# A change to a kernel

A Trainium2 kernel in Tile. Each change is traced through the code before it is run; then its result is given, and at the end why.

## The inputs

From the reference program:

~~~python
D_MODEL = 1024
BATCH = 1
SEQ = 256
DEPTH = 2
SSM_WIDTH = D_MODEL // 4
SSM_GROUP = 16
SSM_GROUPS = SSM_WIDTH // SSM_GROUP
SSM_STATE = 64
HEAD_DIM = 64
DSA_HEADS = (3 * D_MODEL // 8) // HEAD_DIM
DSA_WIDTH = DSA_HEADS * HEAD_DIM
DSA_LATENT = 2 * HEAD_DIM
IDX_HEADS = 4
IDX_DIM = 64
TOPK_MAX = 256
FOX_HEADS = (3 * D_MODEL // 8) // HEAD_DIM
FOX_WIDTH = FOX_HEADS * HEAD_DIM
REL_BUCKETS = 32
REL_MAX_EXACT = 16
REL_MAX_DIST = 128
FFN_HIDDEN = 2816
BLOCK_Q = 128
EPS = 1e-6
NEG = -1e30
IN_SPLITS = (SSM_WIDTH, DSA_WIDTH, DSA_LATENT, IDX_HEADS * IDX_DIM, IDX_DIM, IDX_HEADS,
             FOX_WIDTH, FOX_WIDTH, FOX_WIDTH, FOX_HEADS, D_MODEL, D_MODEL, D_MODEL)
IN_WIDTH = sum(IN_SPLITS)
kernel_name = 'hybrid_s5_dsa_fox_gated_block'
~~~

The reference program's inputs, by name, type and shape:

~~~text
x: float32 [1, 256, 1024]
ffn1_norm: float32 [2, 1024]
ffn1_w_gate: float32 [2, 1024, 2816]
ffn1_w_up: float32 [2, 1024, 2816]
ffn1_w_down: float32 [2, 2816, 1024]
mix_norm: float32 [2, 1024]
w_in: float32 [2, 1024, 5322]
ssm_lambda_re: float32 [2, 16, 64]
ssm_lambda_im: float32 [2, 16, 64]
ssm_log_dt: float32 [2, 16]
ssm_b_re: float32 [2, 16, 64, 16]
ssm_b_im: float32 [2, 16, 64, 16]
ssm_c_re: float32 [2, 16, 16, 64]
ssm_c_im: float32 [2, 16, 16, 64]
ssm_d: float32 [2, 256]
ssm_w_glu: float32 [2, 256, 512]
dsa_kv_norm: float32 [2, 128]
dsa_w_uk: float32 [2, 128, 64]
dsa_w_uv: float32 [2, 128, 64]
rel_bias: float32 [32, 6]
fox_b_f: float32 [2, 6]
w_branch_ssm: float32 [2, 256, 1024]
w_branch_dsa: float32 [2, 384, 1024]
w_branch_fox: float32 [2, 384, 1024]
w_out: float32 [2, 1024, 1024]
ffn2_norm: float32 [2, 1024]
ffn2_w_gate: float32 [2, 1024, 2816]
ffn2_w_up: float32 [2, 1024, 2816]
ffn2_w_down: float32 [2, 2816, 1024]
final_norm: float32 [1024]
~~~

## The kernel

This version passes the check below. Parts that the changes do not touch are left out, as marked.

~~~python
import math
from contextlib import ExitStack
import numpy as np
import concourse.bass as bass
import concourse.tile as tile
from concourse import mybir
F32 = mybir.dt.float32
F32R = mybir.dt.float32r
I32 = mybir.dt.int32
AF = mybir.ActivationFunctionType
OP = mybir.AluOpType
AX = mybir.AxisListType
PSUM = bass.MemoryType.PSUM
DRAM = bass.MemoryType.DRAM
P = 128
T = 256
D = 1024
KT = D // P
F = 2816
FK = F // P
L = 2
H = 6
HD = 64
TOPK = 64
NEG = -1e30
EPS = 1e-6
MAGIC = 12582912.0
U0, QB0, X0, QC0, V0, G0 = 0, 256, 640, 1092, 1860, 2250
CKV, QI, KI, WI, XW = 0, 128, 384, 448, 452
FC, VW = 384, 390
C_FFN1, C_MIX, C_FFN2, C_KV, C_D, C_LRE, C_LIM, C_DT, C_N = 0, 16, 32, 48, 50, 54, 70, 86, 102
ORDER = [("gate", "dsa", 0), ("gate", "dsa", 1), ("gate", "fox", 0), ("gate", "fox", 1), ("gate", "ssm", 0),
         ("branch", "dsa", 0), ("branch", "fox", 0), ("gate", "ssm", 1),
         ("glu", "ssm", 0), ("branch", "dsa", 1), ("branch", "ssm", 0), ("branch", "fox", 1), ("branch", "ssm", 1)]
GATE = {"ssm": 0, "dsa": 1, "fox": 2}
BRANCH_K = {"ssm": 2, "dsa": 3, "fox": 3}
RAW_BUFS = 4
HI_AHEAD = 4
LO_AHEAD = 3
HI_FORCE = 2
LO_FORCE = 1
LATENCY = 0.2
SAME = 0.13
TICK = 1.5
FEED = 0.3
BACKLOG = 1.5
PREP = 0.0
EAGER = 0.0
PACE = 20.0
ST_BUFS = 3
SPILL = 1.0, 1.5
def f_chunks():
    return [(c, min(512, F - c)) for c in range(0, F, 512)]
def plan(a):
    units = []
    def add(w, k0, nk, c0, n):
        k = k0
        while k < k0 + nk:
            m = min(2 if len(units) > 1 else 1, k0 + nk - k)
            units.append((w[k * P:(k + m) * P, c0:c0 + n].rearrange("(k p) c -> p k c", p=P), m, n))
            k += m
    def ffn(l, which):
        wg, wu, wd = (a[f"{which}_w_{n}"][l] for n in ("gate", "up", "down"))
        for i, (c0, n) in enumerate(f_chunks()):
            order = [(wg, 0), (wu, 0), (wg, 4), (wu, 4)] if i == 0 else [(wg, 0), (wg, 4), (wu, 0), (wu, 4)]
            for w, k0 in order:
                add(w, k0, 4, c0, n)
        for d in range(2):
            for k0 in range(0, FK, 4):
                add(wd, k0, min(4, FK - k0), d * 512, 512)
    def mix(l):
        w = a["w_in"][l]
# ... lines 73 to 94 left out
class Clock:
    def __init__(self):
        self.t = dict.fromkeys(("pe", "dve", "act", "pool", "dma"), 0.0)
        self.done = {}
    def ready(self, ap, eng=None):
        t, by = self.done.get(ap.tensor.name, (0.0, eng))
        return t + (SAME if by == eng else LATENCY)
    def put(self, eng, cost, outs, ins):
        start = max([self.t[eng]] + [self.ready(x, eng) for x in ins])
        self.t[eng] = start + cost
        for x in outs:
            self.done[x.tensor.name] = start + cost + (1.8 if eng == "dma" else 0), eng
    def after(self, eng, t):
        self.t[eng] = max(self.t[eng], t)
    def late(self, eng, cost, out, src):
        self.t[eng] += 1.0
        self.done[out.tensor.name] = max(self.t[eng], self.ready(src)) + cost + 1.8, "dma"
    @staticmethod
    def cost(eng, op, out, aps, kw):
# ... lines 114 to 116 left out
        if eng == "pe":
            if op == "transpose":
                return 0.107
            return (4 if aps[1].dtype == F32 else 1) * max(n / 2380, out.shape[0] / 1200)
        scalars = sum(x.shape[1:] == (1,) or list(x.shape[1:]) == [1] for x in aps[2:])
        if eng == "act":
            return 0.05 + n / 1200 + 0.045 * scalars + (0.13 if "accum_out" in kw else 0)
# ... lines 124 to 132 left out
    def __init__(self, eng, name, clock):
        self.eng, self.name, self.clock = eng, name, clock
# ... lines 135 to 154 left out
    def __init__(self, nc, clock):
        self.tensor = Engine(nc.tensor, "pe", clock)
        self.vector = Engine(nc.vector, "dve", clock)
        self.scalar = Engine(nc.scalar, "act", clock)
        self.gpsimd = Engine(nc.gpsimd, "pool", clock)
        self.sync = Engine(nc.sync, "sp", clock)
BANK = "bank"
class Trunk:
    def __init__(self, ctx, tc, a, out):
# ... lines 164 to 167 left out
        pool = lambda **kw: ctx.enter_context(tc.tile_pool(**kw))
# ... lines 169 to 178 left out
        self.bg, self.wait, self.rank, self.due, self.backlog = [], {}, {}, {}, {}
        self.spill = False
        self.units = plan(a)
        self.raw, self.split_tiles, self.freed = {}, {}, {}
        self.n_dma = self.n_hi = self.n_lo = self.n_used = 0
    def bank_free(self):
        return self.tcount - 3 not in self.tlive
    def talloc(self):
        i = self.tcount
        assert self.bank_free(), "a scratch bank is still held"
        self.tcount += 1
        t = self.tp.tile([P, 512], F32, tag="t", name="ps_t")
        self.tlive[i] = t
        return i, t
    def bank(self):
        yield BANK
        return self.talloc()
    def tfree(self, i):
        del self.tlive[i]
    def spawn(self, gen, rank=0, backlog=BACKLOG):
        self.rank[gen] = rank
        self.wait[gen] = None
        self.due[gen], self.backlog[gen] = math.inf, backlog
        self.bg.append(gen)
        return gen
    def urgency(self, g):
        return self.rank[g] if self.clock.t["pe"] < self.due[g] else 0
    def step(self, g):
        self.now = g
        try:
            self.wait[g] = next(g)
        except StopIteration:
            self.bg.remove(g)
    def blocked(self, g):
        w = self.wait[g]
        if w is BANK:
            return not self.bank_free()
        return not w() if callable(w) else w in self.bg
    def when(self, g):
        w = self.wait[g]
        return self.clock.ready(w) if isinstance(w, bass.AP) else 0.0
    def feed(self):
        now, ready = self.clock.t["pe"] + FEED, self.clock.ready
        while self.n_hi < min(self.n_used + HI_AHEAD, self.n_dma) and ready(self.raw[self.n_hi]) <= now:
            self.feed_hi(self.n_hi + 1)
        while self.n_lo < min(self.n_used + LO_AHEAD, self.n_hi) and ready(self.split_tiles[self.n_lo]) <= now:
            self.feed_lo(self.n_lo + 1)
    def tick(self):
        t = self.clock.t
        now = t["pe"]
        while t["pe"] < now + TICK:
            self.feed()
            for g in sorted(self.bg, key=self.urgency):
                if not self.blocked(g) and self.when(g) <= t["pe"] + EAGER and max(t["dve"], t["act"]) <= now + self.backlog[g]:
                    self.step(g)
                    break
            else:
                return
    def finish(self, *gens):
        while any(g in self.bg for g in gens):
            left = [g for g in gens if g in self.bg and not self.blocked(g)]
            left += [g for g in self.bg if g not in gens and not self.blocked(g)]
            assert left, "no generator can go on"
            self.step(min(left, key=lambda g: (g not in gens, self.when(g))))
    def feed_dma(self, upto):
        while self.n_dma < min(upto, len(self.units)):
            ap, nk, n = self.units[self.n_dma]
            t = self.rawp.tile([P, 2, 512], F32, tag="raw", name="raw")
            self.clock.after("dma", self.freed.get(self.n_dma - RAW_BUFS, 0.0))
            self.nc.sync.dma_start(t[:, :nk, :n], ap)
            self.raw[self.n_dma] = t
            self.n_dma += 1
    def feed_hi(self, upto):
        while self.n_hi < min(upto, len(self.units)):
            i = self.n_hi
            _, nk, n = self.units[i]
            self.feed_dma(i + 1)
            hi = self.piecep.tile([P, 2, 512], F32R, tag="hi", name="hi", bufs=HI_AHEAD + 1)
            self.nc.scalar.activation(hi[:, :nk, :n], self.raw[i][:, :nk, :n], AF.Copy)
            self.split_tiles[i] = hi
            self.n_hi += 1
    def feed_lo(self, upto):
        nc = self.nc
        while self.n_lo < min(upto, len(self.units)):
# ... lines 263 to 266 left out
            lo = self.piecep.tile([P, 2, 512], F32R, tag="lo", name="lo", bufs=LO_AHEAD + 1)
# ... lines 268 to 288 left out
    def acc(self, n=2):
        return [self.accp.tile([P, 512], F32, tag="acc", name="ps_acc") for _ in range(n)]
    def mm_tok(self, ps, xs, k0, nk, n, first, last):
        mm = self.nc.tensor.matmul
        for k, hi, lo in self.weights(nk, n):
            k += k0
            xh, xl = xs(k)
            for t in range(2):
                c = slice(t * P, t * P + P)
                mm(ps[t][:, :n], xh[:, c], hi, start=k == first, stop=False)
                mm(ps[t][:, :n], xh[:, c], lo, start=False, stop=False)
                mm(ps[t][:, :n], xl[:, c], hi, start=False, stop=k == last)
                if t == 0:
                    self.tick()
    def mm_col(self, ps, xs, k0, nk, n, first, last):
        mm = self.nc.tensor.matmul
        for k, hi, lo in self.weights(nk, n):
            k += k0
            xh, xl = xs(k)
            for i in range(n // P):
                c = slice(i * P, i * P + P)
                o = ps[i // 2][:, (i % 2) * T:(i % 2) * T + T]
                mm(o, hi[:, c], xh, start=k == first and i % 2 == 0, stop=False, skip_group_check=True)
                mm(o, hi[:, c], xl, start=False, stop=False, skip_group_check=True)
                mm(o, lo[:, c], xh, start=False, stop=k == last, skip_group_check=True)
                if i == 1:
                    self.tick()
    def hx(self, k):
        hi, lo = self.hT[k // 4]
        return hi[:, k % 4], lo[:, k % 4]
    def ts(self, o, i, s1, s2=None, op0=OP.mult, op1=None, eng=None):
        eng = eng or self.nc.vector
        if op1 is None:
            eng.tensor_scalar(o, i, s1, None, op0=op0)
        else:
            eng.tensor_scalar(o, i, s1, s2, op0=op0, op1=op1)
    def scale_rows(self, o, i, s):
        if self.clock.t["act"] < self.clock.t["dve"]:
            self.nc.scalar.activation(o, i, AF.Copy, scale=s)
        else:
            self.ts(o, i, s)
    def copy(self, o, i):
        if self.clock.t["act"] < self.clock.t["dve"]:
            self.nc.scalar.activation(o, i, AF.Copy)
        else:
            self.nc.vector.tensor_copy(o, i)
    def rsqrt(self, y, v, between=None):
        w = v.shape[1]
        m = self.small.tile([P, 2], F32, tag="rsqm", name="rsqm")[:, :w]
        t = self.small.tile([P, 2], F32, tag="rsqt", name="rsqt")[:, :w]
        self.ts(y.bitcast(I32), v.bitcast(I32), -0.5, 1597463007.0, OP.mult, OP.add)
        self.ts(m, v, -0.5)
        c = [slice(i, i + 1) for i in range(w)]
        for n in range(3):
            if n == 2 and between:
                between()
            for i in c:
                self.ts(t[:, i], y[:, i], y[:, i], m[:, i], OP.mult, OP.mult)
            for i in c:
                self.ts(y[:, i], t[:, i], 1.5, y[:, i], OP.add, OP.mult)
    def poly(self, q, z, coefs):
        self.ts(q, z, coefs[0])
        for i, c in enumerate(coefs[1:]):
            self.nc.vector.scalar_tensor_tensor(q, q, float(c), z, op0=OP.add, op1=OP.mult)
            if i % 3 == 2:
                yield
    def exp(self, o, x, tmp):
        nf, r, q = tmp
        stt = self.nc.vector.scalar_tensor_tensor
        self.ts(r, x, -87.0, 88.0, OP.max, OP.min)
        self.ts(nf, r, 1.4426950408889634, MAGIC, OP.mult, OP.add)
        self.ts(nf, nf, MAGIC, None, OP.subtract)
        yield
        stt(r, nf, -0.693359375, r, op0=OP.mult, op1=OP.add)
        stt(r, nf, 2.12194440e-4, r, op0=OP.mult, op1=OP.add)
        yield from self.poly(q, r, [1 / 40320, 1 / 5040, 1 / 720, 1 / 120, 1 / 24, 1 / 6, 0.5, 1.0])
        self.ts(nf.bitcast(I32), nf, 127.0, 8388608.0, OP.add, OP.mult)
        stt(o, q, 1.0, nf, op0=OP.add, op1=OP.mult)
        yield
    def sincos(self, s, c, x, tmp):
        nf, r, z, q = tmp
        stt, tt = self.nc.vector.scalar_tensor_tensor, self.nc.vector.tensor_tensor
        self.ts(nf, x, 1 / math.pi, MAGIC, OP.mult, OP.add)
        self.ts(nf, nf, MAGIC, None, OP.subtract)
        yield
        stt(r, nf, -3.140625, x, op0=OP.mult, op1=OP.add)
        stt(r, nf, -9.67025756835938e-4, r, op0=OP.mult, op1=OP.add)
        stt(r, nf, -6.277114152908325e-7, r, op0=OP.mult, op1=OP.add)
        yield
        self.ts(q, nf, 0.5, MAGIC, OP.mult, OP.add)
        self.ts(q, q, MAGIC, 2.0, OP.subtract, OP.mult)
        tt(nf, nf, q, op=OP.subtract)
        yield
        tt(nf, nf, nf, op=OP.mult)
        self.ts(nf, nf, -2.0, 1.0, OP.mult, OP.add)
        tt(z, r, r, op=OP.mult)
        yield
        f = math.factorial
        yield from self.poly(q, z, [1 / f(13), -1 / f(11), 1 / f(9), -1 / f(7), 1 / f(5), -1 / f(3)])
        stt(s, q, 1.0, r, op0=OP.add, op1=OP.mult)
        tt(s, s, nf, op=OP.mult)
        yield
        yield from self.poly(q, z, [-1 / f(14), 1 / f(12), -1 / f(10), 1 / f(8), -1 / f(6), 1 / f(4), -0.5])
        stt(c, q, 1.0, nf, op0=OP.add, op1=OP.mult)
        yield
    def squares(self, src, ch, ss, ts=(0, 1)):
        for t in ts:
            j = self.small.tile([P, 512], F32, tag="junk", name="junk", bufs=1)
            self.nc.scalar.activation(j, src[:, t, ch * 512:ch * 512 + 512], AF.Square, accum_out=ss[:, t, ch:ch + 1])
        if ch == 0:
            self.ts(ss[:, :, 0], ss[:, :, 0], 1.0 / D, EPS, OP.mult, OP.add)
    def rstd_of(self, ss):
        v = self.small.tile([P, 2], F32, tag="var", name="var")
        r = self.small.tile([P, 2], F32, tag="rstd", name="rstd")
        self.nc.vector.scalar_tensor_tensor(v, ss[:, :, 1], 1.0 / D, ss[:, :, 0], op0=OP.mult, op1=OP.add)
        self.rsqrt(r, v)
        return r
    def norm_T(self, src, gcol, hT):
# ... lines 407 to 409 left out
        for b in range(2):
            i, ps = yield from self.bank()
            for j in range(2):
                k = 2 * b + j
                for t in range(2):
                    nc.tensor.transpose(ps[:, j * T + t * P:j * T + t * P + P], src[:, t, k * P:k * P + P], self.ident)
            yield ps
            if gcol is None:
                h, lw = hi[:, 2 * b:2 * b + 2], lo[:, 2 * b:2 * b + 2]
                p3 = ps.rearrange("p (k t) -> p k t", k=2)
# ... lines 420 to 430 left out
    def new_hT(self, ch):
        return tuple(self.hpool.tile([P, 4, T], F32R, tag=f"h{ch}{n}", name=f"h{ch}{n}") for n in "hl")
    def chunk_done(self, ps, ch, scale, nxt):
# ... lines 434 to 440 left out
        self.squares(x, ch, self.ss)
        if nxt is None:
            for t in range(2):
                c = slice(ch * 512, ch * 512 + 512)
                nc.vector.tensor_tensor(self.y[:, t, c], x[:, t, c], self.fn[:, c], op=OP.mult)
            return None
        self.nexthT[ch] = self.new_hT(ch)
        return self.spawn(self.norm_T(x[:, :, ch * 512:ch * 512 + 512], nxt + 4 * ch, self.nexthT[ch]), -1)
    def last_chunk(self, ps, xs):
        nc, x, y = self.nc, self.x, self.y
        mm = nc.tensor.matmul
        tiles = list(self.weights(4, 512))
        for t in range(2):
            c = slice(t * P, t * P + P)
            for k, hi, lo in tiles:
                xh, xl = xs(FK - 4 + k)
                mm(ps[t], xh[:, c], hi, start=False, stop=False)
                mm(ps[t], xh[:, c], lo, start=False, stop=False)
                mm(ps[t], xl[:, c], hi, start=False, stop=k == 3)
        o = self.out.rearrange("b (t p) d -> p (b t) d", p=P)
        h = slice(512, D)
        c1, c2 = slice(0, 384), slice(384, D)
        def add(t):
            nc.vector.scalar_tensor_tensor(x[:, t, h], ps[t], 0.5, x[:, t, h], op0=OP.mult, op1=OP.add)
            self.squares(x, 1, self.ss, (t,))
        add(0)
        for t in range(2):
            nc.vector.tensor_tensor(y[:, t, h], x[:, t, h], self.fn[:, h], op=OP.mult)
            v = self.small.tile([P, 2], F32, tag="var", name="var")[:, :1]
            r = self.small.tile([P, 2], F32, tag="rstd", name="rstd")[:, :1]
            nc.vector.scalar_tensor_tensor(v, self.ss[:, t, 1:2], 1.0 / D, self.ss[:, t, 0:1], op0=OP.mult, op1=OP.add)
            self.rsqrt(r, v, (lambda: add(1)) if t == 0 else None)
            nc.scalar.activation(y[:, t, c1], y[:, t, c1], AF.Copy, scale=r)
            nc.scalar.dma_start(o[:, t, c1], y[:, t, c1])
            self.ts(y[:, t, c2], y[:, t, c2], r)
            nc.sync.dma_start(o[:, t, c2], y[:, t, c2])
    def new_ss(self):
        self.ss = self.small.tile([P, 2, 2], F32, tag="ss", name="ss")
        self.nexthT = [None, None]
    def ffn(self, nxt):
        nc, tc = self.nc, self.tc
# ... lines 482 to 484 left out
        with tc.tile_pool(name="ffn", bufs=1) as pool:
            ath = pool.tile([P, FK, T], F32R, name="ath")
            atl = pool.tile([P, FK, T], F32R, name="atl")
            rstd = None
            pend = None
            def up_T(act, k0, nk):
                yield act
                for b in range(0, nk, 2):
                    i, ps = yield from self.bank()
                    for j in range(2):
                        for t in range(2):
# ... lines 496 to 503 left out
            for ci, (c0, n) in enumerate(f_chunks()):
# ... lines 505 to 522 left out
                s = pool.tile([P, 2, 512], F32, tag="s", name="s")
                act = pool.tile([P, 2, 512], F32, tag="act", name="act", bufs=2)
# ... lines 525 to 537 left out
                pend = self.spawn(up_T(act, c0 // P, n // P), -1)
            ax = lambda k: (ath[:, k], atl[:, k])
            gens = []
            for d in range(2):
                ps = self.acc()
                last = nxt is None and d == 1
                for k0 in range(0, FK - 4 if last else FK, 2):
                    if d == 0 and k0 + 2 > FK - 2:
# ... lines 546 to 552 left out
    def mix(self, l, nxt):
# ... lines 554 to 558 left out
        with tc.tile_pool(name="mix", bufs=1) as pool:
            self.mp = pool
            self.wuk = pool.tile([P, P], F32, name="wuk")
            self.wuv = pool.tile([P, HD], F32, name="wuv")
            self.bf = pool.tile([P, H], F32, name="bf")
# ... lines 564 to 568 left out
            px = self.acc()
            self.mm_tok(px, self.hx, 0, 4, XW, 0, 7)
            pu = self.acc(1)
            self.mm_col(pu, self.hx, 0, 4, 256, 0, 7)
            self.finish(*self.h_gens)
            rstd = self.rstd_of(ss)
            rhalf = pool.tile([P, 2], F32, name="rhalf")
            self.ts(rhalf, rstd, 0.5)
            diag = pool.tile([P, 2, P], F32, tag="kd", name="diag")
            for t in range(2):
                self.ts(diag[:, t], self.ident, rstd[:, t:t + 1])
            self.mm_tok(px, self.hx, 4, 4, XW, 0, 7)
            i, ps = self.talloc()
            nc.tensor.matmul(ps[:, :T], self.ones, diag.rearrange("p t q -> p (t q)"), start=True, stop=True)
            rb = pool.tile([P, 384], F32, tag="bm", name="rb")[:, :T]
            rb8 = pool.tile([P, 384], F32, tag="fm", name="rb8")[:, :T]
            nc.vector.tensor_copy(rb, ps[:, :T])
            self.ts(rb8, rb, 0.125)
            self.tfree(i)
            xs = pool.tile([P, 2, XW], F32, tag="bl1", name="xs")
            for t in range(2):
                nc.scalar.activation(xs[:, t], px[t][:, :XW], AF.Copy, scale=rstd[:, t:t + 1])
            self.mm_col(pu, self.hx, 4, 4, 256, 0, 7)
            uT = pool.tile([P, 2, T], F32, tag="hh", name="uT", bufs=2)
            self.scaled(uT, [pu[0]], rb, 2)
            gen_x = self.spawn(self.indexer(l, xs), 2)
            gen_s = self.spawn(self.ssm(l, uT), 4)
            vs = pool.tile([P, 2, VW], F32, name="vs")
            pv = self.acc()
            for k0 in (0, 4):
                self.mm_tok(pv, self.hx, k0, 4, VW, 0, 7)
            for t in range(2):
                nc.scalar.activation(vs[:, t], pv[t][:, :VW], AF.Copy, scale=rstd[:, t:t + 1])
            gen_g = self.spawn(self.forget(l, vs), 1)
            qbT = pool.tile([P, 3, T], F32, name="qbT")
            pq = self.acc()
            for k0 in (0, 4):
                self.mm_col(pq, self.hx, k0, 4, 384, 0, 7)
            self.scaled(qbT, pq, rb8, 3)
            self.qbT = qbT
            qcT = pool.tile([P, 3, T], F32, name="qcT")
            kcT = pool.tile([P, 3, T], F32, name="kcT")
            pq = self.acc()
            for k0 in (0, 4):
                self.mm_col(pq, self.hx, k0, 4, 512, 0, 7)
            pk = self.acc(1)
            self.scaled(qcT[:, 0:2], pq[:1], rb8, 2)
            nc.vector.tensor_tensor(qcT[:, 2], pq[1][:, :T], rb8, op=OP.mult)
            nc.vector.tensor_tensor(kcT[:, 0], pq[1][:, T:], rb, op=OP.mult)
            for k0 in (0, 4):
                self.mm_col(pk, self.hx, k0, 4, 256, 0, 7)
            self.scaled(kcT[:, 1:3], pk, rb, 2)
            gen_f = self.spawn(self.fox(gen_g, qcT, kcT, vs), 3)
            gate, merged, left = {}, [None, None], [3, 3]
            mgens = []
            self.new = [None, None]
            for kind, name, d in ORDER:
                if kind == "gate":
                    g = gate[name, d] = pool.tile([P, 2, 512], F32, tag="gate", name="gate", bufs=5)
                    pg = self.acc()
                    for k0 in (0, 4):
                        self.mm_tok(pg, self.hx, k0, 4, 512, 0, 7)
                    for t in range(2):
                        nc.scalar.activation(g[:, t], pg[t], AF.Tanh, scale=rhalf[:, t:t + 1])
                    continue
                if kind == "glu":
                    self.finish(gen_s)
                    self.ssm_T = self.glu()
                    continue
                if name != "ssm":
                    self.finish(*((gen_x,) if name == "dsa" else (gen_g, gen_f)))
                hi, lo = getattr(self, f"{name}_T")
                nk = BRANCH_K[name]
                pb = self.acc()
                self.mm_tok(pb, lambda k: (hi[:, k], lo[:, k]), 0, nk, 512, 0, nk - 1)
                g = gate[name, d]
                left[d] -= 1
                for t in range(2):
                    nc.vector.scalar_tensor_tensor(g[:, t], g[:, t], 1.0, pb[t], op0=OP.add, op1=OP.mult)
                    if merged[d] is not None:
                        m = merged[d][:, t]
                        (nc.gpsimd if left[d] else nc.vector).tensor_tensor(m, m, g[:, t], op=OP.add)
                if merged[d] is None:
                    merged[d] = g
                if not left[d]:
                    self.new[d] = self.new_hT(d)
                    mgens.append(self.spawn(self.norm_T(merged[d], None, self.new[d]), -1))
            self.hT = self.new
            po = [self.acc(), self.acc()]
# ... lines 658 to 665 left out
    def scaled(self, o, ps, r, n):
        for i in range(0, n, 2):
            m = min(2, n - i)
            self.nc.vector.tensor_tensor(o[:, i:i + m], ps[i // 2][:, :m * T].rearrange("p (k t) -> p k t", t=T),
                                         r.unsqueeze(1).to_broadcast([P, m, T]), op=OP.mult)
    PARTS = ((slice(0, P), 0, P), (slice(P, 384), 1, T))
    def indexer(self, l, xs):
        nc, pool = self.nc, self.mp
        stt = nc.vector.scalar_tensor_tensor
        kd = pool.tile([P, 2, 2, HD], F32, tag="kd", name="kd")
        nc.vector.tensor_copy(kd, xs[:, :, KI:KI + HD].unsqueeze(2).to_broadcast([P, 2, 2, HD]))
        wi = pool.tile([P, 2, 4], F32, name="wi")
        self.ts(wi, xs[:, :, WI:WI + 4], 0.5)
        yield xs
        i, ps = yield from self.bank()
        for h in range(2):
            for t in range(2):
                nc.tensor.transpose(ps[:, h * T + t * P:h * T + t * P + P], xs[:, t, QI + h * P:QI + h * P + P], self.ident)
        yield ps
        qk = pool.tile([P, 3, T], F32, tag="bh2", name="qk")
        qiT, kiT = qk[:, :2], qk[:, 2]
        nc.scalar.activation(qiT, ps.rearrange("p (k t) -> p k t", k=2), AF.Copy, scale=0.125)
        self.tfree(i)
        yield kd
        i, ps = yield from self.bank()
        for t in range(2):
            nc.tensor.transpose(ps[:, t * P:t * P + P], kd[:, t].rearrange("p a b -> p (a b)"), self.ident)
        yield ps
        nc.scalar.activation(kiT, ps[:, :T], AF.Copy)
        self.tfree(i)
        yield kiT
        score = pool.tile([P, 384], F32, tag="pt1", name="score", bufs=2)
        for h in range(4):
            i, ps = yield from self.bank()
            r = slice(h % 2 * HD, h % 2 * HD + HD)
            nc.tensor.matmul(ps[:, P:384], qiT[r, h // 2, P:T], kiT[r, :], start=True, stop=True)
            nc.tensor.matmul(ps[:, 0:P], qiT[r, h // 2, 0:P], kiT[r, 0:P], start=True, stop=True)
            yield ps
            rel = pool.tile([P, 384], F32, tag="st1", name="rel", bufs=ST_BUFS)
            nc.scalar.activation(rel, ps[:, :384], AF.Relu)
            self.tfree(i)
            for c, t, n in self.PARTS:
                b = self.ccm[:, T - n:] if h == 0 else score[:, c]
                stt(score[:, c], rel[:, c], wi[:, t, h:h + 1], b, op0=OP.mult, op1=OP.add)
        sc = pool.tile([P, 2], F32, name="sc")
        for t in range(2):
            j = self.small.tile([P, 512], F32, tag="junk", name="junk", bufs=1)
            nc.scalar.activation(j[:, :P], xs[:, t, CKV:CKV + P], AF.Square, accum_out=sc[:, t:t + 1])
        latent = self.spawn(self.latent(l, xs, sc), 1)
        for rd in range(TOPK // 8):
            for c, t, n in self.PARTS:
                m8 = pool.tile([P, 8], F32, tag="m8", name="m8", bufs=2)
                nc.vector.max(m8, score[:, c])
                nc.vector.match_replace(score[:, c], m8, score[:, c], -3e38)
                yield
        madd = pool.tile([P, 384], F32, name="madd")
        self.ts(madd, score, -2e38, NEG, OP.is_gt, OP.mult)
        def bias(h):
            bm = pool.tile([P, 384], F32, tag="bm", name="bm")
            for c, t, n in self.PARTS:
                nc.gpsimd.tensor_tensor(bm[:, c], madd[:, c], self.biasT[:, h, T - n:], op=OP.add)
            return bm
        yield latent
        yield from self.attend(self.qbT, lambda h, r: self.kdT[r, :], bias, lambda h, t: self.vd[:, t], "1")
    def latent(self, l, xs, sc):
        nc, pool = self.nc, self.mp
        self.ts(sc, sc, 1.0 / P, EPS, OP.mult, OP.add)
        rc = pool.tile([P, 2], F32, name="rc")
        self.rsqrt(rc, sc)
        yield
        cn = pool.tile([P, 2, P], F32, tag="kd", name="cn")
        for t in range(2):
            self.ts(cn[:, t], xs[:, t, CKV:CKV + P], rc[:, t:t + 1])
        yield cn
        i, ps = yield from self.bank()
        for t in range(2):
            nc.tensor.transpose(ps[:, t * P:t * P + P], cn[:, t], self.ident)
        yield ps
        cT = pool.tile([P, T], F32, tag="kd", name="cT")
        nc.scalar.activation(cT, ps[:, :T], AF.Copy, scale=self.cols[:, C_KV + l:C_KV + l + 1])
        self.tfree(i)
        yield cT
        i, ps = yield from self.bank()
        nc.tensor.matmul(ps[:, :T], self.wuk, cT, start=True, stop=True)
        for t in range(2):
            nc.tensor.matmul(ps[:, T + t * HD:T + t * HD + HD], cT[:, t * P:t * P + P], self.wuv, start=True, stop=True)
        yield ps
        self.kdT = pool.tile([P, T], F32, name="kdT")
        nc.scalar.activation(self.kdT, ps[:, :T], AF.Copy)
        self.vd = pool.tile([P, 2, HD], F32, name="vd")
        nc.scalar.activation(self.vd, ps[:, T:T + P].rearrange("p (t d) -> p t d", t=2), AF.Copy)
        self.tfree(i)
    def attend(self, qT, keys, bias, vals, s):
        nc, pool = self.nc, self.mp
        hi = pool.tile([P, 3, T], F32R, tag=f"bh{s}", name="bh")
        lo = pool.tile([P, 3, T], F32R, tag=f"bl{s}", name="bl")
        setattr(self, "dsa_T" if s == "1" else "fox_T", (hi, lo))
        scored, used = [], [0]
        def scores():
            bm = bias(0)
            for h in range(H):
                p, r = h // 2, slice(h % 2 * HD, h % 2 * HD + HD)
                k = keys(h, r)
                yield lambda: h < used[0] + ST_BUFS
                i, ps = yield from self.bank()
                nc.tensor.matmul(ps[:, P:384], qT[r, p, P:T], k, start=True, stop=True)
                nc.tensor.matmul(ps[:, 0:P], qT[r, p, 0:P], k[:, 0:P], start=True, stop=True)
                yield ps
                x = pool.tile([P, 384], F32, tag=f"st{s}", name="st", bufs=ST_BUFS)
                mn, rs = (pool.tile([P, 2], F32, tag=f"{n}{s}", name=n, bufs=4) for n in ("mn", "rs"))
                for c, t, n in self.PARTS:
                    nc.vector.tensor_tensor_reduce(x[:, c], ps[:, c], bm[:, c], -1.0, 3e38, OP.add, OP.min, mn[:, t:t + 1])
                self.tfree(i)
                bm = bias(h + 1) if h + 1 < H else None
                for c, t, n in self.PARTS:
                    nc.scalar.activation(x[:, c], x[:, c], AF.Exp, scale=-1.0, bias=mn[:, t:t + 1], accum_out=rs[:, t:t + 1])
                scored.append((x, rs))
        self.spawn(scores(), self.rank[self.now])
        pt = []
        for h in range(H):
            yield lambda: len(scored) > h
            st, rs = scored[h]
            yield st
            ri = pool.tile([P, 2], F32, tag=f"ri{s}", name="ri", bufs=2)
            nc.vector.reciprocal(ri, rs)
            for c, t, n in self.PARTS:
                self.scale_rows(st[:, c], st[:, c], ri[:, t:t + 1])
            yield st
            i, ps = yield from self.bank()
            for b in range(3):
                nc.tensor.transpose(ps[:, b * P:b * P + P], st[:, b * P:b * P + P], self.ident)
            used[0] += 1
            yield ps
            x = pool.tile([P, 384], F32, tag=f"pt{s}", name="pt", bufs=2)
            self.copy(x, ps[:, :384])
            self.tfree(i)
            pt.append(x)
            if h % 2 == 0:
                continue
            yield x
            i, ps = yield from self.bank()
            for e in range(2):
                r = slice(e * HD, e * HD + HD)
                v, x = h - 1 + e, pt[h - 1 + e]
                nc.tensor.matmul(ps[r, 0:T], vals(v, 0), x[:, 0:T], start=True, stop=False, skip_group_check=True,
                                 tile_position=(0, e * HD))
                nc.tensor.matmul(ps[r, P:T], vals(v, 1), x[:, T:384], start=False, stop=True, skip_group_check=True,
                                 tile_position=(0, e * HD))
            yield ps
            nc.scalar.activation(hi[:, h // 2], ps[:, :T], AF.Copy)
            nc.vector.tensor_tensor(lo[:, h // 2], ps[:, :T], hi[:, h // 2].bitcast(F32), op=OP.subtract)
            self.tfree(i)
    def forget(self, l, vs):
        nc, pool = self.nc, self.mp
        tt, stt = nc.vector.tensor_tensor, nc.vector.scalar_tensor_tensor
        tmp = [pool.tile([P, 2, H], F32, name=f"ft{i}") for i in range(6)]
        f, e, z = tmp[:3]
        yield vs
        tt(f, vs[:, :, FC:FC + H], self.bf.unsqueeze(1).to_broadcast([P, 2, H]), op=OP.add)
        self.ts(z, f, -1.0)
        tt(z, z, f, op=OP.min)
        yield
        yield from self.exp(e, z, tmp[3:])
        self.ts(z, e, 2.0, None, OP.add)
        nc.vector.reciprocal(z, z)
        tt(z, z, e, op=OP.mult)
        yield
        tt(tmp[3], z, z, op=OP.mult)
        yield from self.poly(tmp[4], tmp[3], [1 / 15, 1 / 13, 1 / 11, 1 / 9, 1 / 7, 1 / 5, 1 / 3])
        stt(z, tmp[4], 1.0, z, op0=OP.add, op1=OP.mult)
        self.ts(f, f, 0.0, None, OP.min)
        stt(f, z, -2.0, f, op0=OP.mult, op1=OP.add)
        yield f
        i, ps = yield from self.bank()
        for t in range(2):
            nc.tensor.transpose(ps[:H, t * P:t * P + P], f[:, t], self.ident)
        yield ps
        cum = pool.tile([H, T], F32, name="cum")
        self.ts(cum, ps[:H, :T], -1.0)
        self.tfree(i)
        nc.vector.tensor_tensor_scan(cum, self.ones[:H, 0:1].to_broadcast([H, T]), cum, 0.0, op0=OP.mult, op1=OP.add)
        scr = self.dram.tile([H, T], F32, name="cumd")
        nc.gpsimd.dma_start(scr, cum)
        self.negcum = self.spread(scr, 0)
        self.cumd = scr
        yield cum
        i, ps = yield from self.bank()
        for t in range(2):
            nc.tensor.transpose(ps[:, t * H:t * H + H], cum[:, t * P:t * P + P], self.ident[:H, :H])
        yield ps
        self.cumq = pool.tile([P, 2, H], F32, name="cumq")
        self.ts(self.cumq, ps[:, :2 * H].rearrange("p (t h) -> p t h", t=2), -1.0)
        self.tfree(i)
        yield self.negcum
    def spread(self, scr, p):
        n = self.mp.tile([P, 2, T], F32, tag="negcum", name="negcum")
        self.nc.gpsimd.dma_start(n, bass.AP(tensor=scr.tensor, offset=scr.offset + 2 * p * T, ap=[[0, P], [T, 2], [1, T]]))
        return n
    def fox(self, before, qcT, kcT, vs):
        nc, pool = self.nc, self.mp
        yield before
        yield kcT
        def bias(h):
            if h % 2 == 0 and h:
                self.negcum = self.spread(self.cumd, h // 2)
            bm = pool.tile([P, 384], F32, tag="fm", name="fm")
            for c, t, n in self.PARTS:
                nc.gpsimd.tensor_tensor(bm[:, c], self.ccm[:, T - n:], self.cumq[:, t, h:h + 1].to_broadcast([P, n]), op=OP.add)
                nc.gpsimd.tensor_tensor(bm[:, c], bm[:, c], self.negcum[:, h % 2, :n], op=OP.add)
            return bm
        yield from self.attend(qcT, lambda h, r: kcT[r, h // 2, :], bias, lambda h, t: vs[:, t, h * HD:h * HD + HD], "2")
    def ssm(self, l, uT):
        nc, pool = self.nc, self.mp
        tt, gt = nc.vector.tensor_tensor, nc.gpsimd.tensor_tensor
        y = self.yp.tile([P, 2, T], F32, tag="y", name="ps_y")
        uh = pool.tile([P, 2, T], F32R, name="uh")
        ul = pool.tile([P, 2, T], F32R, name="ul")
        bx, cx, mag, cs, sn = self.bx, self.cx, self.mag, self.cs, self.sn
        two = [P, 2, T]
        pend = []
        yield uT
        nc.scalar.activation(uh, uT, AF.Copy)
        yield uh
        tt(ul, uT, uh.bitcast(F32), op=OP.subtract)
        gen, begin = self.now, self.clock.t["pe"]
        for n, c in enumerate((0, 4, 1, 5, 2, 6, 3, 7)):
            self.due[gen] = begin + n * PACE
            if n % 2 == 0:
                us = pool.tile([96, 2, T], F32R, name="us")
# ... lines 895 to 898 left out
                yield us
            i, ps = yield from self.bank()
            for j in range(2):
                nc.tensor.matmul(ps[:, j * T:j * T + T], bx[:, j, c, :], us[:, c // 4], start=True, stop=True)
            yield ps
            t1 = pool.tile(two, F32, tag="t1", name="t1")
            t2 = pool.tile(two, F32, tag="t2", name="t2")
            w = pool.tile(two, F32, tag="w", name="w", bufs=2)
# ... lines 907 to 918 left out
            g1 = pool.tile(two, F32, tag="g1", name="g1")
            g2 = pool.tile(two, F32, tag="g2", name="g2")
            hh = pool.tile(two, F32, tag="hh", name="hh", bufs=2)
# ... lines 922 to 933 left out
        v = pool.tile(two, F32, tag="t1", name="v")
        q = pool.tile(two, F32, tag="t2", name="q")
# ... lines 936 to 942 left out
        tt(q, q, v, op=OP.mult)
# ... lines 944 to 947 left out
    def halves(self, v):
        hi = self.mp.tile([P, 2, T], F32R, tag="hh", name="ah", bufs=2)
        lo = self.mp.tile([P, 2, T], F32R, tag="w", name="al", bufs=2)
        self.nc.scalar.activation(hi, v, AF.Copy, scale=0.5)
        self.nc.vector.scalar_tensor_tensor(lo, v, 0.5, hi.bitcast(F32), op0=OP.mult, op1=OP.subtract)
        return hi, lo
    def ssm_out(self, y, cx, c, hh):
        r = slice(32 * (c % 4), 32 * (c % 4) + 32)
        for j in range(2):
            self.nc.tensor.matmul(y[r, c // 4, :], cx[j][:, c, :], hh[:, j], start=j == 0, stop=j == 1,
                                  tile_position=(0, 32 * (c % 4)))
    def glu(self):
        nc, pool = self.nc, self.mp
        pz = self.acc()
        self.mm_col(pz, lambda k: (self.geT[0][:, k], self.geT[1][:, k]), 0, 2, 512, 0, 1)
        th = pool.tile([P, 2, T], F32, tag="t2", name="th")
        v = pool.tile([P, 2, T], F32, tag="t1", name="av")
        nc.scalar.activation(th, pz[1].rearrange("p (k t) -> p k t", k=2), AF.Tanh, scale=0.5)
        nc.vector.scalar_tensor_tensor(v, th, 1.0, pz[0].rearrange("p (k t) -> p k t", k=2), op0=OP.add, op1=OP.mult)
        return self.halves(v)
    def prep_once(self, pool, begun):
        yield begun
        nc = self.nc
        tt = nc.vector.tensor_tensor
        W = 16
        t3 = [pool.tile([P, W], F32, name=f"e{i}") for i in range(3)]
        dt = pool.tile([P, W], F32, name="dt")
        lr, li = self.cols[:, C_LRE:C_LRE + W], self.cols[:, C_LIM:C_LIM + W]
        yield from self.exp(dt, self.cols[:, C_DT:C_DT + W], t3)
        x = pool.tile([P, W], F32, name="lrdt")
        tt(x, lr, dt, op=OP.mult)
        self.mag = self.const.tile([P, W], F32, name="mag")
        yield from self.exp(self.mag, x, t3)
        ang = pool.tile([P, 8, W], F32, name="ang")
        tt(ang[:, 0], li, dt, op=OP.mult)
# ... lines 983 to 986 left out
        self.er = self.const.tile([P, 8, W], F32, name="er")
        self.ei = self.const.tile([P, 8, W], F32, name="ei")
        t4 = [pool.tile([P, 8, W], F32, name=f"sc{i}") for i in range(4)]
        yield from self.sincos(self.ei, self.er, ang, t4)
        nr, ni, den, t = (pool.tile([P, W], F32, name=n) for n in ("nr", "ni", "den", "t16"))
        tt(nr, self.mag, self.er[:, 0], op=OP.mult)
        self.ts(nr, nr, 1.0, None, OP.subtract)
        tt(ni, self.mag, self.ei[:, 0], op=OP.mult)
        yield
        tt(den, lr, lr, op=OP.mult)
        tt(t, li, li, op=OP.mult)
        tt(den, den, t, op=OP.add)
        nc.vector.reciprocal(den, den)
        yield
        self.sr = self.const.tile([P, W], F32, name="sr")
        self.si = self.const.tile([P, W], F32, name="si")
# ... lines 1003 to 1008 left out
    def loads(self, begun):
        yield begun
        self.nc.sync.dma_start(self.ccm, self.a["c_causal"])
        yield
        self.nc.sync.dma_start(self.x, self.a["x"].rearrange("b (t p) d -> p (b t) d", p=P))
    def prep_bias(self, pool, begun):
        nc = self.nc
        yield begun
        oh = pool.tile([32, 384], F32, name="oh")
        rel = pool.tile([32, H], F32, name="relb")
        anti = pool.tile([P, P], F32, name="anti")
# ... lines 1020 to 1022 left out
        yield anti
        i, ps = yield from self.bank()
        nc.tensor.matmul(ps[:H, :384], rel, oh, start=True, stop=True)
        yield ps
        r = pool.tile([H, 384], F32, name="relrow")
        nc.vector.tensor_copy(r, ps[:H, :384])
        self.tfree(i)
        scr = self.dram.tile([H, 384], F32, name="reld")
        nc.gpsimd.dma_start(scr, r)
        toe = pool.tile([P, H, T], F32, name="toe")
        nc.gpsimd.dma_start(toe, bass.AP(tensor=scr.tensor, offset=scr.offset, ap=[[1, P], [384, H], [1, T]]))
        yield toe
        for h in range(0, H, 2):
            i, ps = yield from self.bank()
            nc.tensor.matmul(ps, anti, toe[:, h:h + 2].rearrange("p h k -> p (h k)"), start=True, stop=True)
            yield ps
            nc.vector.tensor_tensor(self.biasT[:, h:h + 2], ps.rearrange("p (h k) -> p h k", h=2),
                                    self.ccm.unsqueeze(1).to_broadcast([P, 2, T]), op=OP.add)
            self.tfree(i)
    def prep_layer(self, l, pool, first=None):
        nc, a = self.nc, self.a
        tt = nc.vector.tensor_tensor
        yield first
        self.bx = self.const.tile([96, 2, 8, P], F32R, tag="bx", name="bx")
        raw = pool.tile([P, KT, T], F32, tag="sq", name="bxraw")[:96]
        raw = raw.rearrange("p k t -> p (k t)").rearrange("p (j c n) -> p j c n", j=2, c=8)
        nc.gpsimd.dma_start(raw, a["l_b"][l])
        cT = pool.tile([P, 2, 8, 16], F32, name="cT")
        nc.gpsimd.dma_start(cT, a["l_c"][l])
        self.cx = [self.const.tile([P, 8, 32], F32, tag=f"cx{j}", name="cx") for j in range(2)]
# ... lines 1053 to 1062 left out
        p1, p2 = (pool.tile([P, 8, 16], F32, name=f"cp{j}") for j in range(2))
# ... lines 1064 to 1075 left out
        self.cs = self.const.tile([P, 8, T], F32, tag="cs", name="cs")
        self.sn = self.const.tile([P, 8, T], F32, tag="sn", name="sn")
        nc.gpsimd.memset(self.cs[:, :, 0:1], 1.0)
        nc.gpsimd.memset(self.sn[:, :, 0:1], 0.0)
        tmp = pool.tile([P, 8, P], F32, name="dbl")
        gt = nc.gpsimd.tensor_tensor
        for k in range(8):
# ... lines 1083 to 1086 left out
            gt(c1, c0, er, op=OP.mult)
            gt(tmp[:, :, :n], s0, ei, op=OP.mult)
            gt(c1, c1, tmp[:, :, :n], op=OP.subtract)
            gt(s1, s0, er, op=OP.mult)
            gt(tmp[:, :, :n], c0, ei, op=OP.mult)
            gt(s1, s1, tmp[:, :, :n], op=OP.add)
            yield
    def first_T(self, xT, k):
        hi, lo = (n[:, k % 4] for n in self.nexthT[k // 4])
        g = self.cols[:, C_FFN1 + k:C_FFN1 + k + 1]
        self.nc.scalar.activation(hi, xT[:, k], AF.Copy, scale=g)
        self.nc.vector.scalar_tensor_tensor(lo, xT[:, k], g, hi.bitcast(F32), op0=OP.mult, op1=OP.subtract)
    def first_rstd(self, xT, sq):
# ... lines 1100 to 1104 left out
        for n in (4, 2, 1):
            gt(sq[:, :n], sq[:, :n], sq[:, n:2 * n], op=OP.add)
        yield lambda: self.n_used > 5
        i, ps = yield from self.bank()
        for t in range(2):
            nc.tensor.matmul(ps[:, t:t + 1], sq[:, 0, t * P:t * P + P], self.ones[:, 0:1], start=True, stop=True)
        v = self.small.tile([P, 2], F32, tag="var", name="var")
        self.rstd1 = self.small.tile([P, 2], F32, tag="rstd", name="rstd")
# ... lines 1113 to 1116 left out
    def run(self):
        nc, tc, a = self.nc, self.tc, self.a
        cst = self.const
        self.cols = cst.tile([P, C_N], F32, name="cols")
        nc.sync.dma_start(self.cols, a["l_cols"])
        self.x = cst.tile([P, 2, D], F32, name="x")
        self.ident = cst.tile([P, P], F32, name="ident")
        self.ones = cst.tile([P, P], F32, name="ones")
        nc.vector.memset(self.ones, 1.0)
        warm = cst.tile([P, 1], F32, name="warm")
        nc.scalar.activation(warm, self.ones[:, 0:1], AF.Silu)
        self.ccm = cst.tile([P, T], F32, name="ccm")
        self.biasT = cst.tile([P, H, T], F32, name="biasT")
        self.new_ss()
        self.h_gens, self.s_gens = [], []
        for l in range(L):
            with tc.tile_pool(name="prep", bufs=1) as pp:
                gens = []
                if l == 0:
                    xT = pp.tile([P, KT, T], F32, name="xT")
                    sq = pp.tile([P, KT, T], F32, tag="sq", name="sq")
# ... lines 1138 to 1141 left out
                    for k in range(KT):
                        self.first_T(xT, k)
                        if k < 4:
                            self.feed_lo(min(k + 1, LO_AHEAD))
                    nc.gpsimd.dma_start(self.ident, a["c_ident"])
                    self.s_gens = [self.spawn(self.first_rstd(xT, sq))]
                    begun = lambda: self.n_used > 7
                    self.spawn(self.loads(begun), -1)
                    gens += [self.spawn(self.prep_once(pp, begun), 0, PREP), self.spawn(self.prep_bias(pp, begun), 0, PREP)]
                gens.append(self.spawn(self.prep_layer(l, pp, *gens[:1]), 0, PREP))
                self.ffn(C_MIX + 8 * l)
                self.finish(*gens)
            self.spill = True
            self.mix(l, C_FFN2 + 8 * l)
            self.spill = False
            if l == L - 1:
                self.fn, self.y = self.late("fin", [P, D]), self.late("y", [P, 2, D])
                nc.gpsimd.dma_start(self.fn, a["final_norm"].rearrange("(o d) -> o d", o=1).partition_broadcast(P))
            self.ffn(C_FFN1 + 8 * (l + 1) if l + 1 < L else None)
        assert self.n_used == len(self.units)
    def late(self, name, shape):
        return self.ctx.enter_context(self.tc.tile_pool(name=name, bufs=1)).tile(shape, F32, name=name + "_t")
def trunk(tc, out, **a):
    with ExitStack() as ctx:
        t = Trunk(ctx, tc, a, out)
        ctx.enter_context(tc.manual_schedule())
        t.run()
def constants():
    p = np.arange(P)
    k = np.arange(T)
    d = np.maximum(255 - np.arange(384), 0)
    big = 16 + (np.log(np.maximum(d, 1).astype(np.float32) / np.float32(16)) / np.float32(math.log(8)) * np.float32(16)).astype(np.int32)
    bucket = np.where(d < 16, d, np.minimum(big, 31))
    return {
        "c_ident": np.eye(P, dtype=np.float32),
        "c_anti": np.ascontiguousarray(np.eye(P, dtype=np.float32)[::-1]),
        "c_causal": np.where(k[None, :] - P > p[:, None], np.float32(NEG), np.float32(0)),
        "c_buckets": (bucket[None, :] == np.arange(32)[:, None]).astype(np.float32),
    }
def layouts(inputs):
# ... lines 1182 to 1186 left out
    for j, n in enumerate(("ssm_b_re", "ssm_b_im")):
        v = g[n].reshape(L, 8, 2, HD, 16)
        for q in range(2):
            b[:, :, q, :, j, :, q, :] = v[:, None, :, q].transpose(0, 1, 4, 2, 3)
    c = np.stack([g[n].reshape(L, 8, 2, 16, HD).transpose(0, 2, 4, 1, 3).reshape(L, P, 8, 16)
                  for n in ("ssm_c_re", "ssm_c_im")], axis=2)
# ... lines 1193 to 1198 left out
LAID_OUT = ("ffn1_norm", "mix_norm", "ffn2_norm", "dsa_kv_norm", "ssm_d", "ssm_lambda_re", "ssm_lambda_im", "ssm_log_dt",
            "ssm_b_re", "ssm_b_im", "ssm_c_re", "ssm_c_im")
def arguments(inputs):
    return {**{n: v for n, v in inputs.items() if n not in LAID_OUT}, **constants(), **layouts(inputs)}
def kernel(**inputs):
    import concourse.bacc as _bacc
    import concourse.tile as _tile
    from concourse.bass_utils import run_bass_kernel_spmd as _run
    nc = _bacc.Bacc("TRN2", target_bir_lowering=False, num_devices=1)
    arrays, args = {}, {}
    for name, v in arguments(inputs).items():
        v = np.ascontiguousarray(v)
        arrays[f"in_{name}_dram"] = v
        args[name] = nc.dram_tensor(f"in_{name}_dram", v.shape, mybir.dt.from_np(v.dtype), kind="ExternalInput").ap()
    out = nc.dram_tensor("out_0_dram", (1, T, D), F32, kind="ExternalOutput").ap()
# ... lines 1214 to 1218 left out
~~~

## The check

Each version is built for the chip and then run in the instruction-level simulator with its race detector on. The run must end, and the outputs must be finite and agree with the reference within bounds. A version can fail by a data race, a semaphore race, a deadlock, NaN or inf, wrong values, a read of memory that it has not written, or a refusal by the build. The simulator fills memory that was never written with NaN and refuses most reads of bytes that still belong to an earlier tile. Tile gives a tile its slot at its first write; tiles of one tag take their slots in the order in which the code first writes them, while other ready work may be reordered; a deadlock over slots is found when the kernel is built. The race detector takes semaphore waits and drains, with what follows from them, as order. Queue order serves between TensorE's matmuls and transposes, except in the row-tile case below; on another engine it does not order a compute instruction's write after an earlier compute instruction's read, whatever the distance. It also counts as data races, when nothing orders them, two engines on one PSUM bank and 32-partition quadrant, reads included; two matmuls from different row tiles of one tiling mode into one bank and quadrant; and two Pool instructions in which different Q7 cores both read or both write the same 16 partitions, the cores being counted from each operand's start partition. A wait on an engine's compute instruction covers its earlier compute instructions. Most reads of SBUF or PSUM bytes last written under another tensor's name are refused, padding included.

## Change 1, to the kernel above

~~~diff
--- before.py
+++ after.py
@@ -346,12 +346,12 @@
                 self.ts(t[:, i], y[:, i], y[:, i], m[:, i], OP.mult, OP.mult)
             for i in c:
                 self.ts(y[:, i], t[:, i], 1.5, y[:, i], OP.add, OP.mult)
-    def poly(self, q, z, coefs):
+    def poly(self, q, z, coefs, slow=False):
         self.ts(q, z, coefs[0])
         for i, c in enumerate(coefs[1:]):
+            if slow or i % 3 == 2:
+                yield q if slow else None
             self.nc.vector.scalar_tensor_tensor(q, q, float(c), z, op0=OP.add, op1=OP.mult)
-            if i % 3 == 2:
-                yield
     def exp(self, o, x, tmp):
         nf, r, q = tmp
         stt = self.nc.vector.scalar_tensor_tensor
@@ -818,22 +818,27 @@
     def forget(self, l, vs):
         nc, pool = self.nc, self.mp
         tt, stt = nc.vector.tensor_tensor, nc.vector.scalar_tensor_tensor
-        tmp = [pool.tile([P, 2, H], F32, name=f"ft{i}") for i in range(6)]
-        f, e, z = tmp[:3]
+        f, e, z, z2, q = (pool.tile([P, 2, H], F32, name=f"ft{i}") for i in range(5))
         yield vs
         tt(f, vs[:, :, FC:FC + H], self.bf.unsqueeze(1).to_broadcast([P, 2, H]), op=OP.add)
-        self.ts(z, f, -1.0)
-        tt(z, z, f, op=OP.min)
-        yield
-        yield from self.exp(e, z, tmp[3:])
+        yield f
+        stt(z, f, -1.0, f, op0=OP.mult, op1=OP.min)
+        yield z
+        nc.scalar.activation(e, z, AF.Exp)
+        yield e
         self.ts(z, e, 2.0, None, OP.add)
+        yield z
         nc.vector.reciprocal(z, z)
+        yield z
         tt(z, z, e, op=OP.mult)
-        yield
-        tt(tmp[3], z, z, op=OP.mult)
-        yield from self.poly(tmp[4], tmp[3], [1 / 15, 1 / 13, 1 / 11, 1 / 9, 1 / 7, 1 / 5, 1 / 3])
-        stt(z, tmp[4], 1.0, z, op0=OP.add, op1=OP.mult)
         self.ts(f, f, 0.0, None, OP.min)
+        yield z
+        tt(z2, z, z, op=OP.mult)
+        yield z2
+        yield from self.poly(q, z2, [1 / 15, 1 / 13, 1 / 11, 1 / 9, 1 / 7, 1 / 5, 1 / 3], True)
+        yield q
+        stt(z, q, 1.0, z, op0=OP.add, op1=OP.mult)
+        yield z
         stt(f, z, -2.0, f, op0=OP.mult, op1=OP.add)
         yield f
         i, ps = yield from self.bank()
~~~

### Trace

1. The diff, hunk by hunk.
- Hunk 1, `poly`: adds the parameter `slow`. The `yield` moves from after the `scalar_tensor_tensor` to before it. It fires at every `i` when `slow` and hands out `q`, otherwise at `i % 3 == 2` with `None`. Callers: `exp`, `sincos` (both in `prep_once`) and `forget`. No tiles change.
- Hunk 2, `forget`: six tiles `ft0..ft5` become five, `ft0..ft4` = `f, e, z, z2, q`, each `[P, 2, H]` F32 in pool `mix`. The pair `ts` and `tt(min)` becomes one `stt`. `self.exp` on VectorE becomes `nc.scalar.activation(e, z, AF.Exp)`. `self.ts(f, f, 0.0, None, OP.min)` moves earlier. Many `yield`s of tiles are added. No PSUM bank, semaphore or shared tag is named in the hunk.

2. Does hunk 1 alter the arithmetic of `exp` and `sincos`? In `exp` the list has 8 coefficients, so `coefs[1:]` has 7 and `i` runs 0..6. Old: stt0, stt1, stt2, yield, stt3, stt4, stt5, yield, stt6. New: stt0, stt1, yield, stt2, stt3, stt4, yield, stt5, stt6. The sine list gives `i` 0..4 with one yield at 2. The cosine list gives `i` 0..5 with yields at 2 and 5; the old last yield came after stt5 and the new one comes before it. The instructions and their order within the generator are identical. `yield None` equals a bare `yield`: `blocked` evaluates `None in self.bg`, False, and `when` returns 0.0. The temporaries `t3`, `t4` belong to `prep_once` alone, so a different interleaving lets no other generator write `q`.

3. Are the new yielded values handled? `yield f` and `yield vs` already hand out whole tiles of this pool. The new `yield z`, `yield e`, `yield z2`, `yield q` hand out objects made by the same `pool.tile` call. In `blocked`, `w is BANK` is False, and the rest reduces to `w in self.bg`, False. `when` calls `self.clock.ready(w)`, which returns `self.done.get(name, (0.0, eng))` plus a latency, so an unknown name also yields a number. These yields only steer trace order; they emit nothing.

4. Is each new tile written before it is read, under its own name?
- `f` (ft0): written by `tt(f, vs[...FC:FC+H], self.bf...)`, columns 384..389 of `vs`, all 12 elements per partition.
- `z` (ft2): first access is `stt(z, f, -1.0, f, op0=OP.mult, op1=OP.min)`, which writes `z` and reads only `f`.
- `e` (ft1): written by the activation from `z`.
- `z2` (ft3): written by `tt(z2, z, z, op=OP.mult)`.
- `q` (ft4): first access is `self.ts(q, z, coefs[0])` in `poly`, whose `z` is `z2`.
Every first access is a full write. The default tag follows the name, five distinct names with `bufs=1`, so no slot is shared. One tile fewer lowers the pool size. In layer 1 the pool `mix` is opened anew and the same sequence repeats.

5. Is the value unchanged? With `scalar_tensor_tensor` as (in0 op0 scalar) op1 in1, as `exp` uses it in `stt(r, nf, -0.693359375, r, ...)`, `z = min(-f, f) = -|f|`, which the old two lines also gave. Then `e = exp(-|f|)` lies in (0, 1]. Next `z = e + 2`, `z = 1/(e+2)`, `z = e/(e+2)`, at most 1/3. `poly` with 7 coefficients runs `i` 0..5: q = z2/15, then (q+1/13)·z2, down to (q+1/3)·z2. `stt(z, q, 1.0, z)` gives (q+1)·z = atanh(z), and 2·atanh(e/(e+2)) = ln(1+e). The last line gives `f = -2z + min(f, 0)`, the log-sigmoid. For f = 0: e = 1, z = 1/3, 2·atanh(1/3) = 0.6931, result -0.6931.

6. Does the earlier `self.ts(f, f, 0.0, None, OP.min)` clobber a value still needed? Readers of the raw `f` are only `stt(z, f, -1.0, f, ...)`, traced before it. After the clamp `f` is read by `stt(f, z, -2.0, f, ...)`, which wants the clamped value, and then by the transposes. The move is harmless to the result.

7. The new cross-engine chain on `z` and `e`. VectorE writes `z`; ScalarE reads `z` and writes `e`; VectorE `self.ts(z, e, 2.0, None, OP.add)` reads `e` and overwrites `z`. Can the overwrite pass the ScalarE read? That instruction reads `e`, so it waits on the very activation that reads `z`. The kernel writes no semaphores of its own; Tile derives them from tile access history, RAW, WAR and WAW alike, and `tc.manual_schedule()` is unchanged. The same tracking covers the VectorE write of `f` after the VectorE read in the `stt`; that write also follows the wait on the activation, which itself waited on the `stt`. All operands are SBUF, so no bank pairing arises.

8. Operand legality. The `stt` has two SBUF inputs, both `f`, starting at partition 0, so the different-quadrant hang in the Trainium skill, "VectorE: DVE Perf Modes", does not apply. Shape is `[128, 2, 6]` F32, contiguous. The activation is F32 SBUF to SBUF with no pointer operand. Its ScalarE neighbours in `mix` are Copy, Relu, Square, Tanh and the Exp of `attend`; the Trainium skill, "ScalarE: Activation LUTs", puts exp and tanh in one set and states that the compiler places a table load where needed. The wrappers `__getattr__`, `call` and part of `cost` are left out.

9. Accuracy. The same page gives measured exp error up to 165 ULP, computed 187 over [-10, 10], about 2e-5 relative, with a budget of 400. The error of ln(1+e) is e/(1+e) times that, at most about 1e-5 per token. The cumulative sum over 256 tokens could reach about 3e-3 only if every error had one sign and full size; keys that far back carry a large decay when e is large, and when f is large e and the error are small. The dropped clamp to [-87, 88] matters little: the input is never positive and exp of a very negative input tends to 0, giving z = 0 and a finite result. The bound of the check is not printed.

10. Does the new interleaving break a shared resource? `forget` holds no bank during the added yields; its first `self.bank()` comes after `yield f`, and `blocked` guards it by `bank_free`. `fox` begins with `yield before`, blocked while `gen_g` is in `self.bg`, so `cumq`, `negcum` and `cumd` are traced before `bias` reads them. About 17 more steps, each delayed by `when`, finish `forget` later, and `self.finish(gen_g, gen_f)` forces both before `fox_T` is fetched. Shared tags: `bh2` holds `qk`, then fox's `hi`; `gen_x` is finished earlier in ORDER and `qk`'s readers do not depend on fox. `fm` holds `rb8`, whose last reads are traced before `fox` is spawned. A later fox start only widens these gaps. The direct `self.talloc()` in `mix` asserts a free bank; it runs after `self.finish(*self.h_gens)` and `self.finish(*gens)` in `run`, before any mix generator is spawned. Parts of `ffn`, `mix`, `weights` and `ssm` are left out.

11. Weighing. No certain fault was found. The riskiest new access is the overwrite of `z` after the ScalarE read, closed by `self.ts(z, e, 2.0, None, OP.add)` reading `e`. Remaining possibilities, in order: a changed interleaving meeting a slot cycle in unprinted code, then the small exp error against a tight bound. The forecast is a pass.

Verdict before the run: it passes the check (chance of passing: 90 in 100).

### Result

The version deadlocked.

~~~text
DeadlockException: Deadlock detected!
Tile bm_2622 (needed by I-2623, InstTensorTensor from kernel.py::152) is waiting for a slot of tag 'bm' (without tag= or offset=, a tile's tag is its name) of pool 'mix' (bufs=1); all of that tag's slots are held by rb_2001.
Tile raw_2659 (needed by I-2660, InstDMACopy from kernel.py::152) is waiting for a slot of tag 'raw' (without tag= or offset=, a tile's tag is its name) of pool 'raw' (bufs=4); all of that tag's slots are held by raw_2551, raw_2569, raw_2594, raw_2615.
If the tiles on a line above must be live at the same time, raise bufs= for their tag or give some of them another tag.
  line 1219, in kernel: with _tile.TileContext(nc) as tc:
~~~

## Trying a fix

Pool `mix` has one slot for tag `bm`. `rb_2001` holds it, and `bm_2622`, first written by I-2623 in the dsa `bias`, wants it. The last read of `rb` is `self.scaled(kcT[:, 1:3], pk, rb, 2)` in `mix`, but nothing holds `indexer` back until that line is traced. In `forget`, the added `yield`s of tiles, with ScalarE's Exp, leave the rank 1 generator waiting on `when`, so ticks likely go to rank 2 `indexer` and its `latent`; `attend` then traces `bias(0)` too early. Work queued behind it stalls, the weight feed with it: `raw_2659` finds all four `raw` slots held, so the matmuls before that last read never come. A repair can order the dsa `attend` after that read. A gate needs no SBUF, unlike a second slot. The `fm` pair is safe: `fox` is spawned after `rb8`'s last read.

~~~diff
--- before.py
+++ after.py
@@ -592,4 +592,5 @@
             uT = pool.tile([P, 2, T], F32, tag="hh", name="uT", bufs=2)
             self.scaled(uT, [pu[0]], rb, 2)
+            self.rb_read = False
             gen_x = self.spawn(self.indexer(l, xs), 2)
             gen_s = self.spawn(self.ssm(l, uT), 4)
@@ -619,4 +620,5 @@
                 self.mm_col(pk, self.hx, k0, 4, 256, 0, 7)
             self.scaled(kcT[:, 1:3], pk, rb, 2)
+            self.rb_read = True
             gen_f = self.spawn(self.fox(gen_g, qcT, kcT, vs), 3)
             gate, merged, left = {}, [None, None], [3, 3]
@@ -727,4 +729,5 @@
             return bm
         yield latent
+        yield lambda: self.rb_read
         yield from self.attend(self.qbT, lambda h, r: self.kdT[r, :], bias, lambda h, t: self.vd[:, t], "1")
     def latent(self, l, xs, sc):
~~~

With the flag, `bm` is first traced after every read of `rb`, in both layers, since the flag is cleared before each spawn. The first `finish` that names `gen_x` comes after the flag is set, so the gate cannot starve it. `self.qbT` is then surely set too. What remains is a changed interleaving that meets another slot cycle in left-out code, or an error bound that the ScalarE Exp exceeds; both seem less likely than a pass. Chance of passing: 86 in 100.

The patched version passed the check.

The run confirms that ordering the dsa `attend` after the last read of `rb` ends the deadlock; the patched version was not run on a chip. The patch cures the fault and keeps the whole change. It gives up only an `attend` start during the earlier projections. Which `yield` moved the order stays a guess, since part of `cost` is left out. Tag `bh2`, shared by `qk` and fox's `hi`, deserves a like gate.

## Why change 1 failed

An old tile's last read must not wait, through data or through queued work, for the first write of the next tile in its slot. Under `tc.manual_schedule()`, tracing that read first is the plain way to ensure this; here `bias(0)` and work that needs `bm` were traced ahead of it. That rule comes from Tile's slot allocation at first write. Before the change, no line enforced this order: only the `Clock` estimate kept `bias(0)` late enough.

On a chip. The build stops while the instructions are being ordered, so no program exists and nothing reaches a chip.

The trace in hindsight. Step 10 went wrong. It listed "Shared tags: `bh2` ... `fm` holds `rb8`" and never visited `bm`, declared on the line directly above `rb8`. It assumed that only `forget` and `fox` move ("A later fox start only widens these gaps"), while `tick` chooses every generator from the shared `Clock`, so the indexer moves too. The printed code shows `gen_x` spawned before the projections into `pv`, `pq` (twice) and `pk`, with only `yield latent` directly before `attend`. That exposes an unguarded one-slot tag; the trigger itself needed clock arithmetic that is partly left out.

Step 11 placed the slot cycle "in unprinted code"; the contested tag and the lines that use it are printed. Step 3's "only steer trace order" is true, but that order decides slots. Step 10's `bh2` closure is also weak: `fox` can first write `hi` during a `tick` of the gate projections, before any `finish` that names `gen_x`. Its "About 17 more steps" is also wrong: between `yield vs` and the `yield f` before the bank, the new `forget` yields 15 times (six of them in `poly`) and the old one 8 times (four in `exp`, with the `poly` that it calls, and two in `forget`'s own `poly`), so there are 7 more.

To carry over. When a change shifts the yields or estimated costs in a kernel whose trace order comes from a clock model, list every tag that the main path and a background generator share, or that two such generators share, those with one slot first. For each, find what keeps the last read of the tile whose slot is reused from waiting for the new tile's first write.
